# A change to a kernel

A Trainium2 kernel in raw Bass. Each change is traced through the code before it is run; then its result is given, and at the end why.

## The inputs

From the reference program:

~~~python
D_MODEL = 1024
BATCH = 1
SEQ = 1024
DEPTH = 1
HEAD_DIM = 64
CONV_WIDTH = D_MODEL // 2
CONV_K = 3
N_Q_HEADS = (D_MODEL // 2) // HEAD_DIM
N_KV_HEADS = 2
Q_PER_KV = N_Q_HEADS // N_KV_HEADS
ATTN_WIDTH = N_Q_HEADS * HEAD_DIM
KV_WIDTH = N_KV_HEADS * HEAD_DIM
MIX_WIDTH = CONV_WIDTH + ATTN_WIDTH
IN_WIDTH = 3 * CONV_WIDTH + ATTN_WIDTH + 2 * KV_WIDTH
WINDOW = 128
BLOCK = 128
N_BUCKETS = 32
MAX_DISTANCE = 128
N_EXPERTS = 32
TOP_K = 4
D_FF = D_MODEL
SWIGLU_LIMIT = 7.0
SWIGLU_ALPHA = 1.702
MOE_BLOCK = 128
EPS = 1e-5
kernel_name = "hymba_conv_swa_sink_t5_moe_block"
_drawn_inputs = setup_inputs
def setup_inputs(seed: int = 0) -> dict:
    key = jax.random.key(seed)
    ks = jax.random.split(key, 20)
    f32 = jnp.float32
    nrm = lambda k, shape, s: jax.random.normal(k, shape, f32) * s
    return {
        "x": nrm(ks[0], (BATCH, SEQ, D_MODEL), 1.0),
        "norm_mix": 1.0 + nrm(ks[1], (DEPTH, D_MODEL), 0.02),
        "w_in": nrm(ks[2], (DEPTH, D_MODEL, IN_WIDTH), D_MODEL ** -0.5),
        "b_in": nrm(ks[3], (DEPTH, IN_WIDTH), 0.02),
        "conv_w": nrm(ks[4], (DEPTH, CONV_K, CONV_WIDTH), CONV_K ** -0.5),
        "q_norm": 1.0 + nrm(ks[5], (DEPTH, HEAD_DIM), 0.02),
        "k_norm": 1.0 + nrm(ks[6], (DEPTH, HEAD_DIM), 0.02),
        "sinks": nrm(ks[7], (DEPTH, N_Q_HEADS), 1.0),
        "rel_bias": nrm(ks[8], (N_BUCKETS, N_Q_HEADS), 0.1),
        "out_norm_conv": 1.0 + nrm(ks[9], (DEPTH, CONV_WIDTH), 0.02),
        "out_norm_attn": 1.0 + nrm(ks[10], (DEPTH, ATTN_WIDTH), 0.02),
        "w_out": nrm(ks[11], (DEPTH, MIX_WIDTH, D_MODEL), MIX_WIDTH ** -0.5),
        "b_out": nrm(ks[12], (DEPTH, D_MODEL), 0.02),
        "norm_ffn": 1.0 + nrm(ks[13], (DEPTH, D_MODEL), 0.02),
        "w_router": nrm(ks[14], (DEPTH, D_MODEL, N_EXPERTS), D_MODEL ** -0.5),
        "b_router": nrm(ks[15], (DEPTH, N_EXPERTS), 0.01),
        "w1": nrm(ks[16], (DEPTH, N_EXPERTS, D_MODEL, 2 * D_FF), D_MODEL ** -0.5),
        "b1": nrm(ks[17], (DEPTH, N_EXPERTS, 2 * D_FF), 0.02),
        "w2": nrm(ks[18], (DEPTH, N_EXPERTS, D_FF, D_MODEL), D_FF ** -0.5),
        "b2": nrm(ks[19], (DEPTH, N_EXPERTS, D_MODEL), 0.02),
    }
def setup_inputs(seed=0):
    import zlib
    import numpy as np
    out = dict(_drawn_inputs(seed))
    spreads = {}
    factors = {'sinks': 5.325, 'b1': 6.852, 'b2': 7.921}
    for name, (base, spread) in spreads.items():
        noise = np.random.default_rng([zlib.crc32(name.encode()), seed]).standard_normal(out[name].shape)
        drawn = base * np.exp(spread * noise) if base else spread * noise
        out[name] = __import__('jax').numpy.asarray(drawn.astype(out[name].dtype))
    for name, factor in factors.items():
        out[name] = (out[name] * factor).astype(out[name].dtype)
    return out
~~~

## The kernel

This version passes the check below. Parts that the changes do not touch are left out, as marked.

~~~python
from contextlib import ExitStack
import numpy as np
import concourse.bass as bass
from concourse import mybir
ALU = mybir.AluOpType
ACT = mybir.ActivationFunctionType
F32 = mybir.dt.float32
BF16 = mybir.dt.bfloat16
I32 = mybir.dt.int32
U32 = mybir.dt.uint32
AX_X = mybir.AxisListType.X
P = 128
D = 1024
S = 1024
NB = S // P
KD = D // P
CW = 512
CC = CW // P
HD = 64
NH = 8
HALF = NH // 2
NKV = 2
AW = NH * HD
KVW = NKV * HD
# ... lines 25 to 28 left out
NE = 32
# ... lines 30 to 40 left out
PW = 256
# ... lines 42 to 46 left out
C_ID, C_TRI, C_IOTA, C_ONES, C_E, C_PART, C_TOK, C_HOT = 0, 128, 256, 512, 640, 672, 673, 721
# ... lines 48 to 74 left out
    def __init__(self, sem, unit=1, credit=0):
        self.sem, self.unit, self.credit = sem, unit, credit
# ... lines 77 to 79 left out
class Steps:
    def __init__(self, sem, per):
        self.sem, self.per, self.n = sem, per, 0
    def did(self, ins):
        ins.then_inc(self.sem, 1)
        self.n += 1
    def value(self, t):
        return t * self.per + self.n
# ... lines 88 to 91 left out
def head_of(s):
    return HALF * (s // HALF) + 2 * (s % 2) + s % HALF // 2
def mixer(nc, x_rows, out_rows, h2_rows, rel_rows, norm_mix, w_in, b_in, conv_w, q_norm, k_norm, sinks,
          rel_bias, out_norm_conv, out_norm_attn, w_out, b_out, norm_ffn, w_router, b_router, const,
          cst, tri_b, ones_b, picked, gates, before):
    ident = cst[:, C_ID:C_ID + P]
    with ExitStack() as ctx:
        def sb(name, shape, dt=F32):
            return ctx.enter_context(nc.sbuf_tensor(name, shape, dt))
        def ps(name, shape):
            return ctx.enter_context(nc.psum_tensor(name, shape, F32))
        all_sems = []
        def sem(name):
            all_sems.append(ctx.enter_context(nc.semaphore(name)))
            return all_sems[-1]
        credited = []
        def event(name, unit=1, credit=0):
            e = Event(sem(name), unit, credit)
            if credit:
                credited.append(e)
            return e
        w_in_sb = sb("w_in_sb", [P, KD, IN_W])
        w_out_sb = sb("w_out_sb", [P, KD, D])
        w_router_sb = sb("w_router_sb", [P, KD, NE])
        norm_ffn_row = sb("norm_ffn_row", [P, D])
# ... lines 117 to 121 left out
        attn_g_col = vectors[:, 36:40]
        q_norm_col = vectors[:, 40:41]
        k_norm_col = vectors[:, 41:42]
        b_qkv_row = sb("b_qkv_row", [P, AW + 2 * KVW])
        b_out_row = sb("b_out_row", [P, D])
        b_router_row = sb("b_router_row", [P, NE])
        q_scale_col = sb("q_scale_col", [P, 1])
        sink_row = sb("sink_row", [P, NH])
        rel_bias_sb = sb("rel_bias_sb", [NBUCKET, NH])
# ... lines 131 to 141 stand in the diff
        qk_sq = sb("qk_sq", [P, AW + KVW])
        qn = sb("qn", [P, AW])
        kn = sb("kn", [P, NKV, 2, HD])
        qT = sb("qT", [P, NH // 2, P])
        kT = sb("kT", [P, NKV, 2, P])
        v_keys = sb("v_keys", [P, 2, KVW])
        conv_u = sb("conv_u", [P, 2, P])
        conv_x = sb("conv_x", [P, CC, P + 2])
        conv_t = sb("conv_t", [P, 3, P])
        conv_y = sb("conv_y", [P, CC, P])
# ... lines 152 to 164 stand in the diff
        best_i = sb("best_i", [P, 8], U32)
        hot = sb("hot", [P, TOP_K, NE])
        hot_g = sb("hot_g", [P, TOP_K, NE])
        used = [0]
# ... lines 169 to 171 left out
        ss_x, ms_x, rstd_x = cols(1), cols(1), cols(1)
        ss_qk, ms_qk, rstd_qk = cols(NH + NKV), cols(NH + NKV), cols(NH + NKV)
        top, neg_top, sink_gap, sink_exp = cols(NH), cols(NH), cols(NH), cols(NH)
        row_sum, denom, rdenom = cols(NH), cols(NH), cols(NH)
        ss_ca, ms_ca, rstd_ca = cols(2), cols(2), cols(2)
        ss_f, ms_f, rstd_f = cols(1), cols(1), cols(1)
# ... lines 178 to 181 left out
        conv_ss = sb("conv_ss", [P, P])
        ps_q = ps("ps_q", [P, 512])
        ps_kv = ps("ps_kv", [P, 512])
        ps_c = ps("ps_c", [P, 2, 512])
        ps_s = ps("ps_s", [P, 2048])
# ... lines 187 to 192 stand in the diff
        qkv_w_loaded = [sem(f"qkv_w_loaded{i}") for i in range(2)]
        conv_w_loaded = [sem(f"conv_w_loaded{c}") for c in range(CC)]
        out_w_loaded = sem("out_w_loaded")
        cleared = sem("buffers_cleared")
# ... lines 197 to 207 left out
        x_squared = event("x_squared")
# ... lines 209 to 216 left out
        v_ready = event("v_ready")
# ... lines 218 to 222 left out
        conv_done = [event(f"conv_done{c}") for c in range(CC)]
        u_ready = [event(f"u_ready{c}") for c in range(CC)]
        conv_out = [event(f"conv_out{c}", 1, 1) for c in range(CC)]
        conv_squared = event("conv_squared")
        conv_scaled = event("conv_scaled")
        conv_summed = event("conv_summed")
        qk_turned = event("qk_turned")
        k_shifted = event("k_shifted")
        qT_ready = event("qT_ready")
        scored = [event(f"scored_{i}") for i in ("first", "second")]
# ... lines 233 to 246 stand in the diff
        res_loaded = event("res_loaded", 16)
        res_biased = event("res_biased")
        conv_mixed = event("conv_mixed")
        attn_mixed = event("attn_mixed")
        x1_ready = event("x1_ready", 1, 1)
        x1_squared = event("x1_squared")
# ... lines 253 to 258 left out
        parts_read = event("parts_read")
        conv_joined = event("conv_joined")
        routed = event("routed")
        logits_read = event("logits_read", 1, 1)
# ... lines 263 to 269 stand in the diff
        ctx.callback(clear_sems, nc, all_sems)
        block = ctx.enter_context(nc.Block())
        early = [
            (rel_const, const[:, C_HOT:C_W]),
            (rel_bias_sb[:], rel_bias),
            (sink_row[:], sinks[0].partition_broadcast(P)),
            (cst[:], const[:, 0:C_HOT]),
            (vector_rows[0:8, :], norm_mix.rearrange("o (k p) -> (o k) p", p=P)),
# ... lines 278 to 284 stand in the diff
            (vector_rows[41:42, HD:P], k_norm),
        ]
        late = [
            (b_out_row[:], b_out[0].partition_broadcast(P)),
# ... lines 289 to 293 left out
        def wait(eng, e, t):
            eng.wait_ge(e.sem, e.of(t))
        @block.sync
        def _(sp):
            w_rows = w_in[0].rearrange("(k p) n -> p k n", p=P)
            sp.dma_start(x_in[:], x_rows[0:P, :]).then_inc(x_loaded.sem, 16)
            for dst, src in early:
                sp.dma_start(dst, src).then_inc(early_loaded, 16)
            for i in range(2):
                part = slice(i * KD // 2, (i + 1) * KD // 2)
                sp.dma_start(w_in_sb[:, part, QKV0:IN_W], w_rows[:, part, QKV0:IN_W]).then_inc(qkv_w_loaded[i], 16)
            sp.dma_start(b_qkv_row[:], b_in[0, QKV0:IN_W].partition_broadcast(P)).then_inc(qkv_b_loaded, 16)
            sp.wait_ge(rel_made, 1)
            sp.dma_start(rel_rows, rel_row).then_inc(rel_stored, 16)
            def load_conv_w(c):
                for j in range(3):
                    first = j * CW + c * P
                    sp.dma_start(w_in_sb[:, :, first:first + P], w_rows[:, :, first:first + P]).then_inc(conv_w_loaded[c], 16)
            load_conv_w(0)
            sp.wait_ge(rel_stored, 16)
            slanted = bass.AP(tensor=rel_rows.tensor, offset=0, ap=[[1, P], [REL_W, NH], [1, 2 * P]])
            sp.dma_start(probs[:], slanted).then_inc(bias_loaded, 16)
            for c in range(1, CC):
# ... lines 317 to 323 stand in the diff
            def load_residual(t):
                wait(sp, x1_ready, t - 1)
                sp.dma_start(x_res[:], x_rows[bass.ds(t * P, P), :]).then_inc(res_loaded.sem, 16)
            with sp.Fori(0, NB - 1) as t:
# ... lines 328 to 331 left out
        def _(pool):
# ... lines 333 to 336 left out
            nc.gpsimd.memset(v_keys[:], 0.0).then_inc(cleared, 1)
# ... lines 338 to 341 left out
            def rsqrt(mean, t, src, dst, done):
                wait(pool, mean, t)
                nc.gpsimd.tensor_tensor(dst, src, minus_half[:, 0:src.shape[1]], ALU.pow).then_inc(done.sem, 1)
# ... lines 345 to 348 left out
            def add_taps_pool(t, c):
# ... lines 350 to 354 left out
                pool.wait_ge(pstep.sem, pstep.value(t))
                pstep.did(nc.gpsimd.tensor_tensor(conv_t[:, 1, :], conv_t[:, 2, :], conv_t[:, 1, :], ALU.add))
                pool.wait_ge(pstep.sem, pstep.value(t))
                nc.gpsimd.tensor_tensor(conv_t[:, 2, :], conv_t[:, 1, :], conv_t[:, 0, :], ALU.add).then_inc(tapped[c].sem, 1)
            def one_block(t, more, first=False):
# ... lines 360 to 362 left out
                if first:
                    wait(pool, biased[1], t)
                    nc.gpsimd.tensor_tensor(bias_all[:, :, 0:P], bias_prev[:],
                                            cst[:, C_ONES:C_ONES + P].unsqueeze(1).broadcast_to([P, NH, P]),
                                            ALU.mult).then_inc(bias_switched, 1)
                add_taps_pool(t, 3)
                for i in range(CC):
                    wait(pool, conv_out[i], t)
                wait(pool, conv_mixed, t - 1)
                nc.gpsimd.tensor_tensor(conv_s[:], conv_y[:], conv_g_col.unsqueeze(2).broadcast_to([P, CC, P]),
# ... lines 373 to 384 left out
                one_block(t, True)
            one_block(NB - 1, False)
        @block.scalar
# ... lines 388 to 394 stand in the diff
                wait(act, qk_ready, n)
                nc.scalar.activation(qk_sq[:], qk[:], ACT.Square).then_inc(qk_squared.sem, 1)
            def add_u_bias(t, c):
                wait(act, conv_done[c], t)
                if c < 2:
                    wait(act, conv_out[c + 2], t - 1)
                else:
# ... lines 402 to 407 stand in the diff
            square_qk(0)
            act.wait_ge(scale_made, 1)
# ... lines 410 to 416 stand in the diff
                nc.scalar.activation(kT[:, :, 1, :], ps_s[:, 512:512 + 2 * P].rearrange("p (v k) -> p v k", v=2),
# ... lines 418 to 439 stand in the diff
                for i in range(2):
                    wait(act, h2_turned[i], t)
                    nc.scalar.copy(h2T[:, 4 * i:4 * i + 4, :], ps_s[:, 512 * i:512 * i + 512].rearrange(
# ... lines 443 to 448 left out
                nc.scalar.activation(exp4, best[:, 0:TOP_K], ACT.Exp, bias=neg_best,
                                     accum_out=sum4).then_inc(best_exped.sem, 1)
# ... lines 451 to 455 left out
        def _(dve):
            def mean(ss, ms, width):
                return nc.vector.tensor_scalar(ms, ss, 1.0 / width, EPS, ALU.mult, ALU.add)
            def x_to_mean(n):
                wait(dve, x_squared, n)
                mean(ss_x, ms_x, D).then_inc(x_mean.sem, 1)
            def read_hT(n, i):
                wait(dve, x_turned[i], n)
                nc.vector.tensor_tensor(hT[:, 4 * i:4 * i + 4, :],
                                        ps_c[:, i, :].rearrange("p (k q) -> p k q", k=4),
                                        norm_mix_col[:, 4 * i:4 * i + 4].unsqueeze(2).broadcast_to([P, 4, P]),
                                        ALU.mult).then_inc(hT_ready[i].sem, 1)
            def read_qkv(n):
# ... lines 469 to 473 left out
                nc.vector.tensor_copy(v_keys[:, 0, :], v_keys[:, 1, :]).then_inc(v_shifted.sem, 1)
                wait(dve, v_shifted, n)
                nc.vector.tensor_tensor(v_keys[:, 1, :], ps_kv[:, KVW:2 * KVW], b_qkv_row[:, AW + KVW:],
                                        ALU.add).then_inc(v_ready.sem, 1)
            def norm_qk(n):
# ... lines 479 to 482 left out
                mean(ss_qk, ms_qk, HD).then_inc(qk_mean.sem, 1)
# ... lines 484 to 492 left out
            def gate_input(t, c):
                wait(dve, conv_done[c], t)
                wait(dve, u_ready[c], t)
                nc.vector.scalar_tensor_tensor(out=conv_x[:, c, 2:], in0=ps_c[:, c % 2, P:2 * P],
                                               scalar=b_in_col[:, CC + c:CC + c + 1], in1=conv_u[:, c % 2, :],
                                               op0=ALU.add, op1=ALU.mult).then_inc(gated[c].sem, 1)
            def add_taps(t, c):
                wait(dve, gated[c], t)
                then_wait(t, nc.vector.tensor_scalar(conv_t[:, 0, :], conv_x[:, c, 2:], conv_w_col[:, 2, c:c + 1],
                                                     None, ALU.mult))
                then_wait(t, nc.vector.scalar_tensor_tensor(
                    out=conv_t[:, 1, :], in0=conv_x[:, c, 1:P + 1], scalar=conv_w_col[:, 1, c:c + 1],
                    in1=conv_t[:, 0, :], op0=ALU.mult, op1=ALU.add))
                nc.vector.scalar_tensor_tensor(
                    out=conv_t[:, 2, :], in0=conv_x[:, c, 0:P], scalar=conv_w_col[:, 0, c:c + 1],
                    in1=conv_t[:, 1, :], op0=ALU.mult, op1=ALU.add).then_inc(tapped[c].sem, 1)
            def gate_output(t, c):
                wait(dve, tapped[c], t)
                nc.vector.scalar_tensor_tensor(out=conv_y[:, c, :], in0=ps_c[:, c % 2, 0:P], scalar=b_in_col[:, c:c + 1],
                                               in1=conv_t[:, 2, :], op0=ALU.add, op1=ALU.mult).then_inc(conv_out[c].sem, 1)
            def then_wait(t, ins):
                vstep.did(ins)
                dve.wait_ge(vstep.sem, vstep.value(t))
            def add_bias(t, i):
                part = slice(i * HALF, (i + 1) * HALF)
                nc.vector.tensor_tensor(probs[:, part, :], ps_heads[:, part, :], bias_all[:, part, :],
                                        ALU.add).then_inc(biased[i].sem, 1)
            def find_top(t, i):
                part = slice(i * HALF, (i + 1) * HALF)
                then_wait(t, nc.vector.tensor_tensor(top[:, part], denom[:, part], sink_slots[:, part], ALU.max))
# ... lines 523 to 528 stand in the diff
            nc.vector.tensor_copy(sink_slots[:].rearrange("p (g b a) -> p g b a", g=2, b=2),
                                  sink_row[:].rearrange("p (g a b) -> p g b a", g=2, b=2)).then_inc(slots_made, 1)
            nc.vector.tensor_copy(rel_bias_slots[:].rearrange("p (g b a) -> p g b a", g=2, b=2),
                                  rel_bias_sb[:].rearrange("p (g a b) -> p g b a", g=2, b=2)).then_inc(slots_made, 1)
            dve.wait_ge(rel_summed, 1)
            nc.vector.tensor_tensor(rel_row, ps_s[0:NH, 0:REL_W], rel_const[0:NH, REL_W:2 * REL_W],
                                    ALU.add).then_inc(rel_made, 1)
            dve.wait_ge(vectors_turned, 1)
            nc.vector.tensor_copy(vectors[:], ps_s[:, 512:554]).then_inc(vectors_ready, 1)
# ... lines 538 to 544 left out
            nc.vector.tensor_copy(bias_prev[:], ps_heads[:, :, 0:P]).then_inc(bias_flipped, 1)
            nc.vector.tensor_copy(bias_all[:, :, P:2 * P], ps_heads[:, :, P:2 * P]).then_inc(bias_flipped, 1)
            dve.wait_ge(bias_flipped, 2)
            nc.vector.tensor_copy(tri_b[:], cst[:, C_TRI:C_TRI + P])
            nc.vector.tensor_copy(ones_b[:], cst[:, C_ONES:C_ONES + P])
# ... lines 550 to 605 stand in the diff
                wait(dve, conv_mixed, t)
# ... lines 607 to 612 stand in the diff
                wait(dve, attn_mixed, t)
                nc.vector.scalar_tensor_tensor(out=x1[:], in0=ps_s[:, D:2 * D], scalar=rstd_ca[:, 1:2],
                                               in1=x1[:], op0=ALU.mult, op1=ALU.add).then_inc(x1_ready.sem, 1)
                if more:
                    read_hT(t + 1, 1)
                wait(dve, x1_squared, t)
                mean(ss_f, ms_f, D).then_inc(f_mean.sem, 1)
                wait(dve, f_rstd, t)
                nc.vector.scalar_tensor_tensor(out=h2[:], in0=x1[:], scalar=rstd_f, in1=norm_ffn_row[:],
# ... lines 622 to 633 left out
                then_wait(t, nc.vector.tensor_tensor(
                    hot[:], cst[:, C_E:C_E + NE].unsqueeze(1).broadcast_to([P, TOP_K, NE]),
                    best_f[:, 0:TOP_K].unsqueeze(2).broadcast_to([P, TOP_K, NE]), ALU.is_equal))
                then_wait(t, nc.vector.tensor_reduce(picked[:, bass.ds(t, 1), :].rearrange("p o e -> p (o e)"),
                                                     hot[:].rearrange("p k e -> p e k"), AX_X, ALU.max))
# ... lines 639 to 642 left out
                then_wait(t, nc.vector.reciprocal(rsum4, sum4))
                then_wait(t, nc.vector.tensor_scalar(gate4, exp4, rsum4, None, ALU.mult))
                then_wait(t, nc.vector.tensor_tensor(hot_g[:], hot[:], gate4.unsqueeze(2).broadcast_to([P, TOP_K, NE]),
# ... lines 646 to 654 left out
        def _(pe):
            def turn_x(n, i):
                for k in range(4 * i, 4 * i + 4):
                    last = pe.transpose(ps_c[:, i, (k % 4) * P:(k % 4 + 1) * P], xn[:, k * P:(k + 1) * P], ident)
                last.then_inc(x_turned[i].sem, 1)
            def project_q(n):
                for k in range(KD):
# ... lines 662 to 664 left out
                    pe.matmul(ps_q[:], hT[:, k, :], w_in_sb[:, k, QKV0:QKV0 + AW], start=(k == 0), stop=(k == KD - 1))
            def project_kv(n, ks=range(KD)):
                for k in ks:
                    last = pe.matmul(ps_kv[:, 0:2 * KVW], hT[:, k, :], w_in_sb[:, k, QKV0 + AW:IN_W],
# ... lines 669 to 671 left out
            def route_quarters(t):
                for r in range(2):
                    wait(pe, h2T_ready[r], t)
                    for g in range(4):
                        k = 4 * r + g
                        last = pe.matmul(ps_parts[g * NE:(g + 1) * NE, :], w_router_sb[:, k, :], h2T[:, k, :],
                                         start=(r == 0), stop=(r == 1), tile_position=(0, g * NE))
                last.then_inc(parts_routed.sem, 1)
            def project_conv(t, c, parts=range(3)):
                pe.wait_ge(conv_w_loaded[c], 48)
                for j in parts:
                    for k in range(KD):
                        first = j * CW + c * P
                        last = pe.matmul(ps_c[:, c % 2, j * P:(j + 1) * P], w_in_sb[:, k, first:first + P],
# ... lines 686 to 706 stand in the diff
                      start=True, stop=True).then_inc(rel_summed, 1)
            pe.transpose(ps_s[:, 512:554], vector_rows, ident[0:42, 0:42]).then_inc(vectors_turned, 1)
            wait(pe, x_normed, 0)
# ... lines 710 to 715 left out
            for i in range(4):
                last = pe.matmul(ps_s[:, i * 512:(i + 1) * 512], rel_const[:, 2 * REL_W:], probs[:, 2 * i:2 * i + 2, :].rearrange(
                    "p h k -> p (h k)"), start=True, stop=True)
# ... lines 719 to 725 stand in the diff
                    pe.transpose(ps_s[:, i * P:(i + 1) * P], qn[:, i * P:(i + 1) * P], ident)
                for i in range(NKV):
# ... lines 728 to 735 stand in the diff
                    h = head_of(s)
                    a = HD * (h % 2)
                    last = pe.matmul(ps_heads[:, s, :], qT[a:a + HD, h // 2, :],
                                     kT[a:a + HD, h // (NH // NKV), :, :].rearrange("p j k -> p (j k)"),
# ... lines 740 to 781 stand in the diff
                    project_q(t + 1)
                wait(pe, h2_ready, t)
                for i in range(2):
                    for k in range(4 * i, 4 * i + 4):
                        last = pe.transpose(ps_s[:, k * P:(k + 1) * P], h2[:, k * P:(k + 1) * P], ident)
# ... lines 787 to 794 left out
                last = pe.matmul(ps_route, route_parts[:], cst[:, C_STACK:C_STACK + NE], start=True, stop=True)
# ... lines 796 to 799 left out
def experts(nc, h2_rows, out_rows, w1, b1, w2, b2, cst, tri_b, ones_b, picked, gates, before):
    ident = cst[:, C_ID:C_ID + P]
    ones = cst[:, C_ONES:C_ONES + P]
# ... lines 803 to 806 left out
    with ExitStack() as ctx:
        def sb(name, shape, dt=F32):
            return ctx.enter_context(nc.sbuf_tensor(name, shape, dt))
        def ps(name, shape):
            return ctx.enter_context(nc.psum_tensor(name, shape, F32))
        def sem(name):
            return ctx.enter_context(nc.semaphore(name))
        credited = []
        def event(name, unit=1, credit=0):
            e = Event(sem(name), unit, credit)
            if credit:
                credited.append(e)
            return e
        def wait(eng, e, t):
            eng.wait_ge(e.sem, e.of(t))
# ... lines 822 to 867 left out
        earlier = sb("earlier", [P, P])
        order = sb("order", [P, P], BF16)
        ends = sb("ends", [1, len(SIZES)], I32)
        ended, started, first, held, size, past = (sb(n, [P, 1]) for n in ("ended", "started", "first", "held", "size", "past"))
# ... lines 872 to 889 left out
        rstep = Steps(sem("routing_step"), 0)
# ... lines 891 to 955 left out
        def _(sp):
            def load_pieces(i, e):
                w, first = (w1, 2 * i * PW) if 2 * i < P1 else (w2, (2 * i - P1) * PW)
                src = w[0, e, :, first:first + 2 * PW].rearrange("o (k p) f -> p (o k) f", p=P)
                sp.dma_start(w_slot[:, i, :, :], src).then_inc(w_loaded[i].sem, 16)
            sp.wait_ge(pool_moved.sem, 32)
            sp.wait_ge(rows_moved.sem, 16)
            wide, narrow_jobs = job_counts(sp)
            with sp.If(wide > 0):
                with sp.Fori(0, wide) as q:
                    e = expert_of(sp, q)
                    for i in range(LOADS):
                        wait(sp, w_used[i], q - 1)
                        load_pieces(i, bass.ds(e, 1))
            with sp.If(narrow_jobs > 0):
                with sp.Fori(0, narrow_jobs) as t:
                    q = t + wide
                    e = expert_of(sp, q)
                    for i in range(LOADS):
                        wait(sp, w_used[i], q - 1)
                        load_pieces(i, bass.ds(e, 1))
                        if i == W1_LOADS - 1:
                            wait(sp, hid_read[W1_LOADS - 1], t - 1)
                            src = b1[0, bass.ds(e, 1), :].rearrange("o f -> (o f)")
                            sp.dma_start(b1_row[:], src.partition_broadcast(P)).then_inc(b1_loaded.sem, 16)
                    wait(sp, out_read[1], t - 1)
                    src = b2[0, bass.ds(e, 1), :].rearrange("o f -> (o f)")
                    sp.dma_start(b2_row[:], src.partition_broadcast(P)).then_inc(b2_loaded.sem, 16)
        @block.gpsimd
        def _(pool):
            pool.dma_start(y_rows[0:NE, 0, :], b1[0, :, 0:D]).then_inc(pool_moved.sem, 16)
            pool.dma_start(y_rows[0:NE, 1, :], b1[0, :, D:2 * D]).then_inc(rows_moved.sem, 16)
# ... lines 988 to 1006 left out
            def get(done, i, n):
                nc.gpsimd.indirect_dma_start(
                    out=x_got[0:n, i, :], out_offset=None, in_=h2_rows,
                    in_offset=bass.IndirectOffsetOnAxis(ap=idx_next[0:n, i:i + 1], axis=0)).then_inc(done.sem, 16)
# ... lines 1011 to 1052 left out
        def _(act):
            nc.scalar.copy(iota_b[:], cst[:, C_IOTA:C_IOTA + CAP]).then_inc(counters_copied, 1)
            nc.scalar.copy(entry[:, :, 0], cst[:, C_TOK:C_TOK + NB]).then_inc(counters_copied, 1)
            nc.scalar.copy(entry[:, :, 1], cst[:, C_TOK + NB:C_TOK + 2 * NB]).then_inc(counters_copied, 1)
            for bank in ps_flat:
                nc.scalar.activation(bank, cst[:, 0:2 * CAP], ACT.Copy, scale=0.0).then_inc(units_cleared, 1)
            act.wait_ge(biases_read, 3)
            def wide_job(q):
# ... lines 1061 to 1068 left out
                for p in range(P1, PIECES):
                    wait(act, unit_done[p], q)
                    for u in range(2):
                        m = 2 * (p - P1) + u
                        last = nc.scalar.activation(yT[:, m, :], ps_unit[p % RING][:, u, :], ACT.Identity,
                                                    bias=b2_cur[:, m:m + 1])
# ... lines 1075 to 1092 left out
        def _(dve):
            v = nc.vector
            def then_wait(ins):
                rstep.did(ins)
                dve.wait_ge(rstep.sem, rstep.n)
# ... lines 1098 to 1105 left out
            def read_list(t):
# ... lines 1107 to 1112 left out
                v.tensor_reduce(gate_next[:], list_sb[:, :, 2:5], AX_X, ALU.add).then_inc(gate_summed.sem, 1)
            then_wait(v.scalar_tensor_tensor(out=token[:], in0=cst[:, C_TOK:C_TOK + NB], scalar=32.0,
# ... lines 1115 to 1123 left out
            then_wait(v.tensor_scalar(limits[:, 0, :], cst[:, C_IOTA:C_IOTA + last_size], float(SIZE_STEP), float(SIZES[0]),
                                      ALU.mult, ALU.add))
            then_wait(v.tensor_scalar(marks[:], cst[:, C_IOTA:C_IOTA + len(SIZES)], float(P),
# ... lines 1127 to 1140 left out
            then_wait(v.tensor_scalar(first[:], started[:], job, -float(CAP), ALU.subtract, ALU.mult))
            then_wait(v.scalar_tensor_tensor(out=junk_e[:, 2, :], in0=cst[:, C_E:C_E + NE], scalar=ended[:], in1=counts[:],
                                             op0=ALU.is_equal, op1=ALU.mult, accum_out=held[:]))
            then_wait(v.tensor_scalar(past[:], ended[:], NE - 0.5, 4096.0, ALU.is_gt, ALU.mult))
            then_wait(v.scalar_tensor_tensor(out=limits[:, 1, :], in0=limits[:, 0, :], scalar=first[:],
                                             in1=held[:].broadcast_to([P, last_size]), op0=ALU.add, op1=ALU.is_lt,
                                             accum_out=size[:]))
# ... lines 1148 to 1153 left out
            v.tensor_copy(fields[:, 2:3], first[:]).then_inc(fields_cast, 1)
            then_wait(v.tensor_tensor(other[:], counts[:].unsqueeze(1).broadcast_to([P, NB, NE]), rank[:], ALU.subtract))
            then_wait(v.tensor_tensor(other[:], other[:], token[:].unsqueeze(2).broadcast_to([P, NB, NE]), ALU.add))
# ... lines 1157 to 1162 left out
            v.tensor_scalar(order[:], cst[:, C_IOTA:C_IOTA + P], order_rank[:], None, ALU.is_equal).then_inc(order_ready, 1)
# ... lines 1164 to 1203 left out
            turned = ps_flat[0].rearrange("p (j u e) -> p j u e", u=2, e=NE)
            b1_units = b1T[:].rearrange("p (j u) e -> p j u e", u=2)
            v.tensor_copy(b1_units[:, :, 0, :], turned[:, :, 0, :]).then_inc(biases_read, 1)
            v.tensor_scalar(b1_units[:, :, 1, :], turned[:, :, 1, :], 1.0, None, ALU.add).then_inc(biases_read, 1)
# ... lines 1208 to 1244 left out
            def read_narrow_list(t):
# ... lines 1246 to 1250 left out
                v.tensor_reduce(gate_next[:, 0:1], list_sb[:, 0, 2:5], AX_X, ALU.add).then_inc(gate_summed.sem, 1)
# ... lines 1252 to 1313 left out
        def _(pe):
# ... lines 1315 to 1330 left out
            def piece(q, p, n):
# ... lines 1332 to 1335 left out
                first = p % 2 * PW
# ... lines 1337 to 1401 left out
            def biases():
                pe.wait_ge(pool_moved.sem, 32)
                pe.wait_ge(rows_moved.sem, 16)
                for m in range(2 * P1):
                    first = (m // 2) * PW + m % 2
# ... lines 1407 to 1443 left out
def program(nc, x, norm_mix, w_in, b_in, conv_w, q_norm, k_norm, sinks, rel_bias, out_norm_conv,
# ... lines 1445 to 1449 left out
    with ExitStack() as ctx:
        cst = ctx.enter_context(nc.sbuf_tensor("cst", [P, C_HOT], F32))
# ... lines 1452 to 1455 left out
        before = ctx.enter_context(nc.sbuf_tensor("before", [P, NB + 1, NE], BF16))
# ... lines 1457 to 1480 left out
~~~

## The check

Each version is built for the chip and then run in the instruction-level simulator with its race detector on. The run must end, and the outputs must be finite and agree with the reference within bounds. A version can fail by a data race, a semaphore race, a deadlock, NaN or inf, wrong values, a read of memory that it has not written, or a refusal by the build. The simulator fills memory that was never written with NaN and refuses most reads of bytes that still belong to an earlier tile.

## Change 1, to the kernel above

~~~diff
--- before.py
+++ after.py
@@ -131,11 +131,9 @@
         rel_bias_slots = sb("rel_bias_slots", [NBUCKET, NH])
         sink_slots = sb("sink_slots", [P, NH])
         minus_half = sb("minus_half", [P, NH + NKV])
-        bias_prev = sb("bias_prev", [P, NH, P])
         bias_all = sb("bias_all", [P, NH, 2 * P])
         x_in = sb("x_in", [P, D])
         x_res = sb("x_res", [P, D])
-        junk = sb("junk", [P, D])
         xn = sb("xn", [P, D])
         hT = sb("hT", [P, KD, P])
         qk = sb("qk", [P, AW + KVW])
@@ -152,13 +150,16 @@
         conv_sq = sb("conv_sq", [P, CC, P])
         conv_s = sb("conv_s", [P, CC, P])
         probs = sb("probs", [P, NH, 2 * P])
-        pT = sb("pT", [P, 2, 2 * P])
-        attn = sb("attn", [P, AW])
+        pT = sb("pT", [P, 2, 2, HALF * P])
+        diag = sb("diag", [P, NH, P])
+        attn_ss = sb("attn_ss", [P, P])
         attnT = sb("attnT", [P, CC, P])
         x1 = sb("x1", [P, D])
         h2 = sb("h2", [P, D])
         h2T = sb("h2T", [P, KD, P])
         small = sb("small", [P, 160])
+        bias_prev = h2[:].rearrange("p (h q) -> p h q", h=NH)
+        attn_sq = qk_sq[:, 0:AW].rearrange("p (c q) -> p c q", c=CC)
         rel_const = x1[:, 0:2 * REL_W + P]
         vector_rows = h2[0:42, 0:P]
         rel_row = h2T[:].rearrange("p k q -> p (k q)")[0:NH, 0:REL_W]
@@ -187,6 +188,7 @@
         ps_heads = ps_s[:].rearrange("p (h k) -> p h k", h=NH)
         ps_route = ps_s[:, 1024:1024 + NE]
         ps_parts = ps_s[:, 1536:1536 + P]
+        ps_turned = [[ps_q[:], ps_kv[:]], [ps_s[:, 1024:1536], ps_s[:, 1536:2048]]]
         early_loaded = sem("early_loaded")
         late_loaded = sem("late_loaded")
         qkv_b_loaded = sem("qkv_b_loaded")
@@ -233,14 +235,14 @@
         biased = [event(f"biased_{i}") for i in ("first", "second")]
         bias_switched = sem("bias_switched")
         neg_ready = [event(f"neg_ready_{i}") for i in ("first", "second")]
-        exped = [event(f"exped{h}") for h in range(NH)]
-        sink_exped = event("sink_exped")
-        p_turned = [event(f"p_turned{h}") for h in range(NH)]
-        pT_ready = [event(f"pT_ready{h}") for h in range(NH)]
-        av_done = [event(f"av_done{h}", 1, 1) for h in range(NH)]
-        attn_ready = event("attn_ready")
+        exped = [event(f"exped_{i}") for i in ("first", "second")]
+        diag_ready = [event(f"diag_ready_{i}") for i in ("first", "second")]
+        p_turned = [[event(f"p_turned_{i}{j}") for j in range(2)] for i in ("first", "second")]
+        pT_ready = [[event(f"pT_ready_{i}{j}") for j in range(2)] for i in ("first", "second")]
+        av_done = event("av_done")
         attn_squared = event("attn_squared")
-        attn_turned = event("attn_turned")
+        attn_joined = event("attn_joined")
+        attn_summed = event("attn_summed")
         attnT_ready = event("attnT_ready")
         ca_mean = event("conv_attn_mean")
         ca_rstd = event("conv_attn_rstd")
@@ -263,7 +265,7 @@
         stored = event("rows_stored", 32, 1)
         best_ready = event("best_ready")
         best_exped = event("best_exped")
-        vstep = Steps(sem("vector_step"), 21)
+        vstep = Steps(sem("vector_step"), 23)
         pstep = Steps(sem("pool_step"), 8)
         gated = [event(f"gated{c}") for c in range(CC)]
         tapped = [event(f"tapped{c}") for c in range(CC)]
@@ -278,7 +280,8 @@
             (vector_rows[8:20, :], b_in[:, 0:QKV0].rearrange("o (k p) -> (o k) p", p=P)),
             (vector_rows[20:32, :], conv_w.rearrange("o j (c p) -> (o j c) p", p=P)),
             (vector_rows[32:36, :], out_norm_conv.rearrange("o (k p) -> (o k) p", p=P)),
-            (vector_rows[36:40, :], out_norm_attn.rearrange("o (k p) -> (o k) p", p=P)),
+            (vector_rows[36:40, 0:HD], out_norm_attn[:, 0:AW // 2].rearrange("o (h d) -> (o h) d", d=HD)),
+            (vector_rows[36:40, HD:P], out_norm_attn[:, AW // 2:AW].rearrange("o (h d) -> (o h) d", d=HD)),
             (vector_rows[40:41, 0:HD], q_norm),
             (vector_rows[40:41, HD:P], q_norm),
             (vector_rows[41:42, 0:HD], k_norm),
@@ -317,7 +320,11 @@
                 load_conv_w(c)
             for dst, src in late:
                 sp.dma_start(dst, src).then_inc(late_loaded, 16)
-            sp.dma_start(w_out_sb[:], w_out[0].rearrange("(k p) n -> p k n", p=P)).then_inc(out_w_loaded, 16)
+            sp.dma_start(w_out_sb[:, 0:CC, :], w_out[0, 0:CW, :].rearrange("(k p) n -> p k n", p=P)).then_inc(out_w_loaded, 16)
+            for i in range(2):
+                first = CW + i * AW // 2
+                sp.dma_start(w_out_sb[i * HD:(i + 1) * HD, CC:, :],
+                             w_out[0, first:first + AW // 2, :].rearrange("(h d) n -> d h n", d=HD)).then_inc(out_w_loaded, 16)
             def load_block(n, rows):
                 wait(sp, x_normed, n)
                 sp.dma_start(x_in[:], rows).then_inc(x_loaded.sem, 16)
@@ -388,7 +395,7 @@
         def _(act):
             def prepare(n):
                 wait(act, x_loaded, n)
-                nc.scalar.activation(junk[:], x_in[:], ACT.Square, accum_out=ss_x).then_inc(x_squared.sem, 1)
+                nc.scalar.activation(xn[:], x_in[:], ACT.Square, accum_out=ss_x).then_inc(x_squared.sem, 1)
                 wait(act, x_rstd, n)
                 nc.scalar.activation(xn[:], x_in[:], ACT.Copy, scale=rstd_x).then_inc(x_normed.sem, 1)
             def square_qk(n):
@@ -402,6 +409,14 @@
                     wait(act, conv_out[c - 2], t)
                 nc.scalar.activation(conv_u[:, c % 2, :], ps_c[:, c % 2, 2 * P:3 * P], ACT.Identity,
                                      bias=b_in_col[:, 2 * CC + c:2 * CC + c + 1]).then_inc(u_ready[c].sem, 1)
+            def exp_half(t, i):
+                wait(act, neg_ready[i], t)
+                for h in range(HALF):
+                    s = HALF * i + h
+                    nc.scalar.activation(probs[:, s, :], probs[:, s, :], ACT.Exp, bias=neg_top[:, s:s + 1],
+                                         accum_out=row_sum[:, s:s + 1])
+                part = slice(i * HALF, (i + 1) * HALF)
+                nc.scalar.activation(sink_exp[:, part], sink_gap[:, part], ACT.Exp).then_inc(exped[i].sem, 1)
             prepare(0)
             act.wait_ge(vectors_ready, 1)
             nc.scalar.activation(q_scale_col[:], q_norm_col, ACT.Copy, scale=HD ** -0.5).then_inc(scale_made, 1)
@@ -410,7 +425,6 @@
             act.wait_ge(cleared, 6)
             def one_block(t, more):
                 add_u_bias(t, 0)
-                add_u_bias(t, 1)
                 wait(act, qk_turned, t)
                 nc.scalar.copy(kT[:, :, 0, :], kT[:, :, 1, :]).then_inc(k_shifted.sem, 1)
                 wait(act, k_shifted, t)
@@ -418,22 +432,20 @@
                                      ACT.Copy, scale=k_norm_col)
                 nc.scalar.activation(qT[:].rearrange("p h q -> p (h q)"), ps_s[:, 0:512],
                                      ACT.Copy, scale=q_scale_col[:]).then_inc(qT_ready.sem, 1)
+                add_u_bias(t, 1)
+                exp_half(t, 0)
                 add_u_bias(t, 2)
-                for s in range(NH):
-                    if s % HALF == 0:
-                        wait(act, neg_ready[s // HALF], t)
-                    nc.scalar.activation(probs[:, s, :], probs[:, s, :], ACT.Exp, bias=neg_top[:, s:s + 1],
-                                         accum_out=row_sum[:, s:s + 1]).then_inc(exped[s].sem, 1)
+                exp_half(t, 1)
                 add_u_bias(t, 3)
-                nc.scalar.activation(sink_exp, sink_gap, ACT.Exp).then_inc(sink_exped.sem, 1)
                 wait(act, conv_out[3], t)
                 nc.scalar.activation(conv_sq[:], conv_y[:], ACT.Square).then_inc(conv_squared.sem, 1)
                 if more:
                     prepare(t + 1)
-                wait(act, attn_ready, t)
-                nc.scalar.activation(junk[:, 0:AW], attn[:], ACT.Square, accum_out=ss_ca[:, 1:2]).then_inc(attn_squared.sem, 1)
+                wait(act, attnT_ready, t)
+                nc.scalar.activation(qk_sq[:, 0:AW], ps_c[:, 0, :],
+                                     ACT.Square).then_inc(attn_squared.sem, 1)
                 wait(act, x1_ready, t)
-                nc.scalar.activation(junk[:], x1[:], ACT.Square, accum_out=ss_f).then_inc(x1_squared.sem, 1)
+                nc.scalar.activation(h2[:], x1[:], ACT.Square, accum_out=ss_f).then_inc(x1_squared.sem, 1)
                 act.dma_start(out_rows[bass.ds(t * P, P), :], x1[:]).then_inc(stored.sem, 16)
                 wait(act, h2_ready, t)
                 act.dma_start(h2_rows[bass.ds(t * P, P), :], h2[:]).then_inc(stored.sem, 16)
@@ -523,6 +535,17 @@
                 nc.vector.tensor_tensor(sink_gap[:, part], sink_slots[:, part], top[:, part], ALU.subtract)
                 nc.vector.tensor_scalar(neg_top[:, part], top[:, part], -1.0, None,
                                         ALU.mult).then_inc(neg_ready[i].sem, 1)
+            def normalise(t, i):
+                part = slice(i * HALF, (i + 1) * HALF)
+                wait(dve, exped[i], t)
+                then_wait(t, nc.vector.tensor_tensor(denom[:, part], row_sum[:, part], sink_exp[:, part], ALU.add))
+                then_wait(t, nc.vector.reciprocal(rdenom[:, part], denom[:, part]))
+                nc.vector.tensor_tensor(diag[:, part, :], ident.unsqueeze(1).broadcast_to([P, HALF, P]),
+                                        rdenom[:, part].unsqueeze(2).broadcast_to([P, HALF, P]),
+                                        ALU.mult).then_inc(diag_ready[i].sem, 1)
+            def read_turned(t, i, j):
+                wait(dve, p_turned[i][j], t)
+                nc.vector.tensor_copy(pT[:, i, j, :], ps_turned[i][j]).then_inc(pT_ready[i][j].sem, 1)
             dve.wait_ge(cleared, 6)
             x_to_mean(0)
             dve.wait_ge(early_loaded, all_early)
@@ -550,56 +573,50 @@
             def one_block(t, more, first=False):
                 vstep.n = 0
                 then_wait(t, nc.vector.tensor_copy(conv_x[:, :, 0:2], conv_x[:, :, P:P + 2]))
-                for c in range(2):
-                    gate_input(t, c)
-                    add_taps(t, c)
-                    gate_output(t, c)
-                gate_input(t, 2)
+                gate_input(t, 0)
+                add_taps(t, 0)
+                gate_output(t, 0)
+                gate_input(t, 1)
                 wait(dve, scored[0], t)
                 if not first:
                     dve.wait_ge(bias_switched, 1)
-                wait(dve, av_done[NH - 1], t - 1)
                 add_bias(t, 0)
                 wait(dve, biased[0], t)
                 then_wait(t, nc.vector.tensor_reduce(denom[:, 0:HALF], probs[:, 0:HALF, :], AX_X, ALU.max))
                 wait(dve, scored[1], t)
                 add_bias(t, 1)
                 find_top(t, 0)
+                add_taps(t, 1)
+                gate_output(t, 1)
                 wait(dve, biased[1], t)
                 then_wait(t, nc.vector.tensor_reduce(denom[:, HALF:NH], probs[:, HALF:NH, :], AX_X, ALU.max))
                 find_top(t, 1)
+                normalise(t, 0)
+                gate_input(t, 2)
+                normalise(t, 1)
                 gate_output(t, 2)
-                for s in range(NH):
-                    wait(dve, p_turned[s], t)
-                    if s >= 2:
-                        wait(dve, av_done[s - 2], t)
-                    nc.vector.tensor_copy(pT[:, s % 2, :], (ps_q, ps_kv)[s % 2][:, 0:2 * P]).then_inc(pT_ready[s].sem, 1)
-                    if s == 2:
-                        gate_input(t, 3)
-                    elif s == 6:
-                        gate_output(t, 3)
-                wait(dve, sink_exped, t)
-                then_wait(t, nc.vector.tensor_tensor(denom, row_sum, sink_exp, ALU.add))
-                then_wait(t, nc.vector.reciprocal(rdenom.rearrange("p (g a b) -> p g b a", g=2, b=2),
-                                                   denom.rearrange("p (g b a) -> p g b a", g=2, b=2)))
+                gate_input(t, 3)
+                read_turned(t, 0, 0)
+                read_turned(t, 0, 1)
+                gate_output(t, 3)
+                read_turned(t, 1, 0)
+                read_turned(t, 1, 1)
                 if more:
                     x_to_mean(t + 1)
                 wait(dve, conv_squared, t)
                 nc.vector.tensor_reduce(conv_ss[:], conv_sq[:].rearrange("p c q -> p q c"), AX_X,
                                         ALU.add).then_inc(conv_joined.sem, 1)
-                wait(dve, av_done[NH - 1], t)
-                nc.vector.tensor_tensor(attn[:].rearrange("p (h d) -> p h d", d=HD),
-                                        ps_c[:, 0, :].rearrange("p (h d) -> p h d", d=HD),
-                                        rdenom.unsqueeze(2).broadcast_to([P, NH, HD]), ALU.mult).then_inc(attn_ready.sem, 1)
+                wait(dve, av_done, t)
+                nc.vector.tensor_tensor(attnT[:].rearrange("p (a b) q -> p a b q", b=2),
+                                        ps_c[:, 0, :].rearrange("p (a b q) -> p a b q", b=2, q=P),
+                                        attn_g_col.rearrange("p (b a) -> p a b", a=2).unsqueeze(3).broadcast_to([P, 2, 2, P]),
+                                        ALU.mult).then_inc(attnT_ready.sem, 1)
+                wait(dve, attn_squared, t)
+                nc.vector.tensor_reduce(attn_ss[:], attn_sq.rearrange("p c q -> p q c"), AX_X,
+                                        ALU.add).then_inc(attn_joined.sem, 1)
+                wait(dve, attn_summed, t)
                 wait(dve, conv_summed, t)
-                nc.vector.tensor_copy(ss_ca[:, 0:1], ps_kv[:, 2 * P:2 * P + 1]).then_inc(vstep.sem, 1)
-                vstep.n += 1
-                wait(dve, attn_turned, t)
-                nc.vector.tensor_tensor(attnT[:], ps_c[:, 1, :].rearrange("p (c q) -> p c q", c=CC),
-                                        attn_g_col.unsqueeze(2).broadcast_to([P, CC, P]),
-                                        ALU.mult).then_inc(attnT_ready.sem, 1)
-                dve.wait_ge(vstep.sem, vstep.value(t))
-                wait(dve, attn_squared, t)
+                then_wait(t, nc.vector.tensor_copy(ss_ca, ps_kv[:, 2 * P:2 * P + 2]))
                 mean(ss_ca, ms_ca, CW).then_inc(ca_mean.sem, 1)
                 if more:
                     read_hT(t + 1, 0)
@@ -607,6 +624,8 @@
                 wait(dve, ca_rstd, t)
                 wait(dve, res_biased, t)
                 wait(dve, stored, t - 1)
+                if first:
+                    dve.wait_ge(bias_switched, 1)
                 dve.wait_ge(late_loaded, all_late)
                 then_wait(t, nc.vector.scalar_tensor_tensor(out=x1[:], in0=ps_s[:, 0:D], scalar=rstd_ca[:, 0:1],
                                                             in1=x_res[:], op0=ALU.mult, op1=ALU.add))
@@ -686,21 +705,28 @@
                                          hT[:, k, :], start=(k == 0), stop=(k == KD - 1))
                 if parts[-1] == 2:
                     last.then_inc(conv_done[c].sem, 1)
-            def turn_p(t, s):
-                wait(pe, exped[s], t)
-                if s >= 2:
-                    wait(pe, pT_ready[s - 2], t)
+            def turn_p(t, i):
+                wait(pe, diag_ready[i], t)
                 for j in range(2):
-                    last = pe.transpose((ps_q, ps_kv)[s % 2][:, j * P:(j + 1) * P], probs[:, s, j * P:(j + 1) * P], ident)
-                last.then_inc(p_turned[s].sem, 1)
-            def attend(t, s):
-                h = head_of(s)
-                kv = h // (NH // NKV)
-                wait(pe, pT_ready[s], t)
+                    for h in range(HALF):
+                        s = HALF * i + h
+                        last = pe.matmul(ps_turned[i][j][:, h * P:(h + 1) * P], probs[:, s, j * P:(j + 1) * P], diag[:, s, :],
+                                         start=True, stop=True)
+                    last.then_inc(p_turned[i][j].sem, 1)
+            def attend(t):
+                wait(pe, v_ready, t)
+                wait(pe, conv_out[2], t)
                 for j in range(2):
-                    last = pe.matmul(ps_c[:, 0, h * HD:(h + 1) * HD], pT[:, s % 2, j * P:(j + 1) * P],
-                                     v_keys[:, j, kv * HD:(kv + 1) * HD], start=(j == 0), stop=(j == 1))
-                last.then_inc(av_done[s].sem, 1)
+                    for i in range(2):
+                        wait(pe, pT_ready[i][j], t)
+                    for i in range(2):
+                        last = pe.matmul(ps_c[i * HD:(i + 1) * HD, 0, :], v_keys[:, j, i * HD:(i + 1) * HD], pT[:, i, j, :],
+                                         start=(j == 0), stop=(j == 1), tile_position=(0, i * HD))
+                last.then_inc(av_done.sem, 1)
+            def sum_squares(t, joined, ss, i, done):
+                wait(pe, joined, t)
+                pe.matmul(ps_kv[:, 2 * P + i:2 * P + i + 1], ss[:], cst[:, C_ONES:C_ONES + 1],
+                          start=True, stop=True).then_inc(done.sem, 1)
             pe.wait_ge(early_loaded, all_early)
             pe.wait_ge(slots_made, 2)
             pe.matmul(ps_s[0:NH, 0:REL_W], rel_bias_slots[:], rel_const[0:NBUCKET, 0:REL_W],
@@ -719,7 +745,7 @@
             last.then_inc(bias_turned, 1)
             def one_block(t, more):
                 project_conv(t, 0)
-                project_conv(t, 1)
+                project_conv(t, 1, (0,))
                 wait(pe, qk_normed, t)
                 pe.wait_ge(bias_flipped, 2)
                 for i in range(NH // 2):
@@ -728,8 +754,7 @@
                     last = pe.transpose(ps_s[:, 512 + i * P:512 + (i + 1) * P],
                                         kn[:, i, :, :].rearrange("p j d -> p (j d)"), ident)
                 last.then_inc(qk_turned.sem, 1)
-                wait(pe, conv_out[0], t)
-                project_conv(t, 2)
+                project_conv(t, 1, (1, 2))
                 wait(pe, qT_ready, t)
                 wait(pe, logits_read, t - 1)
                 for s in (0, 2, 1, 3, 4, 6, 5, 7):
@@ -740,42 +765,33 @@
                                      start=True, stop=True)
                     if s % HALF == HALF - 1:
                         last.then_inc(scored[s // HALF].sem, 1)
+                wait(pe, conv_out[0], t)
+                project_conv(t, 2)
                 wait(pe, conv_out[1], t)
-                project_conv(t, 3, (0, 1))
-                turn_p(t, 0)
-                project_conv(t, 3, (2,))
-                for s in range(NH):
-                    if s + 1 < NH:
-                        turn_p(t, s + 1)
-                    if s == 0:
-                        wait(pe, conv_out[2], t)
-                        wait(pe, v_ready, t)
-                    attend(t, s)
+                project_conv(t, 3)
+                for i in range(2):
+                    turn_p(t, i)
+                attend(t)
                 wait(pe, conv_scaled, t)
                 wait(pe, biased[1], t)
-                pe.wait_ge(out_w_loaded, 16)
+                pe.wait_ge(out_w_loaded, 48)
                 for n in range(2):
                     for k in range(CC):
                         last = pe.matmul(ps_s[:, n * 512:(n + 1) * 512], conv_s[:, k, :],
                                          w_out_sb[:, k, n * 512:(n + 1) * 512], start=(k == 0), stop=(k == CC - 1))
                     if n == 0:
-                        wait(pe, conv_joined, t)
-                        pe.matmul(ps_kv[:, 2 * P:2 * P + 1], conv_ss[:], cst[:, C_ONES:C_ONES + 1],
-                                  start=True, stop=True).then_inc(conv_summed.sem, 1)
-                        wait(pe, attn_ready, t)
-                        wait(pe, conv_out[3], t)
-                        for c in range(CC):
-                            turned = pe.transpose(ps_c[:, 1, c * P:(c + 1) * P], attn[:, c * P:(c + 1) * P], ident)
-                        turned.then_inc(attn_turned.sem, 1)
+                        sum_squares(t, conv_joined, conv_ss, 0, conv_summed)
                 last.then_inc(conv_mixed.sem, 1)
+                sum_squares(t, attn_joined, attn_ss, 1, attn_summed)
+                wait(pe, attnT_ready, t)
                 if more:
                     wait(pe, x_normed, t + 1)
+                    wait(pe, conv_out[3], t)
                     turn_x(t + 1, 0)
-                wait(pe, attnT_ready, t)
                 for n in range(2):
                     for k in range(CC):
                         last = pe.matmul(ps_s[:, D + n * 512:D + (n + 1) * 512], attnT[:, k, :],
-                                         w_out_sb[:, CC + k, n * 512:(n + 1) * 512], start=(k == 0), stop=(k == CC - 1))
+                                         w_out_sb[:, CC + head_of(k), n * 512:(n + 1) * 512], start=(k == 0), stop=(k == CC - 1))
                 last.then_inc(attn_mixed.sem, 1)
                 if more:
                     turn_x(t + 1, 1)
~~~

### Trace

1. The hunks in order.
 - Buffers: `bias_prev` becomes a view of `h2`. `junk` and `attn` go. `pT` grows to [P,2,2,512]; `diag` and `attn_ss` are new; `attn_sq` views `qk_sq[:, 0:512]`.
 - PSUM: `ps_turned` names `ps_q`, `ps_kv` and the two upper banks of `ps_s`.
 - Events: the per-head `exped` becomes per-half, `p_turned` and `pT_ready` become per half and per `j`, and `av_done` becomes a single event. `av_done` loses its credit. `vstep` goes from 21 to 23.
 - Loads: `out_norm_attn` rows split into two DMAs, `w_out` into three.
 - ACT: squares go to `xn`, `qk_sq` and `h2`; `exp_half` is added.
 - DVE: `normalise` and `read_turned` are added, the conv work moves, and there is an extra `bias_switched` wait.
 - PE: `turn_p` multiplies by `diag`, `attend` writes transposed output, `sum_squares` is added.

2. Head mapping. `head_of(0..3)` = 0, 2, 1, 3, and slots 4..7 add 4.
 - `attend` puts half i at partitions 64i, slot h at columns 128h, with kv = i, which matches head//4.
 - The gain: slot 2a+b takes column 2b+a, so slots 0..3 take 0, 2, 1, 3. Row 36+h carries head h in columns 0:64 and head 4+h in 64:128.
 - The weights: `w_out_sb[i*64+d, CC+h]` holds row 512+256i+64h+d, read at `CC + head_of(k)`. All three agree.
 - The product `probs.T @ diag` gives probs[q,k]·rdenom[q], so values arrive normalised.

3. Sum of squares. `attn_ss[p,q]` adds four slots and the ones-matmul adds 128 partitions: 512 values per token, divided by `CW` = 512. The second start in `ps_kv` (column 257) clears bits, not the data in column 256; the Trainium skill's PSUM page says only bits are cleared. DVE waits on both sums before copying two columns.

4. `vstep` count. Shift 1, taps 2+2, reduces 2, `find_top` 2: 9. The old block then had denom, reciprocal, ss copy and x1 (13), leaving 8 in the tail to make 21. The new one has normalise 4, ss copy 1, x1 1: 15, plus the same 8 = 23. `out_w_loaded` 48 is three DMAs. The early list gains one entry; the line setting `all_early` is left out.

5. Can `h2` be overwritten while Pool still needs `bias_prev`? In block 0 Pool reads it after `biased[1]` and increments `bias_switched`. The first new writer is `activation(h2[:], x1[:], ACT.Square...)` after `x1_ready`, and DVE issues x1 only after `dve.wait_ge(bias_switched, 1)`. Going in, DVE has waited `vectors_turned`, so the PE read of `vector_rows` is over. In later blocks, `wait(dve, stored, t - 1)` before x1 covers the h2 store, and ACT itself waited `h2_turned[i]` of t-1. DVE's real h2 comes after `x1_squared`.

6. `xn` as scratch: does Square for t+1 hit PE still transposing xn of t? ACT has by then waited `conv_done` of t, whose matmuls need hT, which was read after `x_turned`. Between Square and Copy stands `wait(act, x_rstd, n)`.

7. `qk_sq`: does anyone still read or need it? DVE's reading for block t preceded `qk_normed`, hence `qk_turned`, which ACT waited. The next `square_qk(t+1)` needs `qk_ready` t+1, which the DVE raises after `wait(dve, attn_summed, t)`, itself downstream of `attn_joined`.

8. `ps_c` bank 0 has a sequence of users. `attend` waits `conv_out[2]`; DVE reads after `av_done`; ACT squares after `attnT_ready`, so no collision between those two. The overwrite is `turn_x(t + 1, 0)`, where PE names only `attnT_ready`, `x_normed` and `conv_out[3]`. Does it race ACT's square? Just before, `sum_squares(t, attn_joined, ...)` blocks PE, and DVE raises `attn_joined` after `wait(dve, attn_squared, t)`. That closes it. Bank 1 for `turn_x(t + 1, 1)` has `conv_out[3]`.

9. `ps_turned`. Half 0 overwrites `ps_q`/`ps_kv`; the last DVE reads there were `read_qkv(t)`, earlier in the strict-FIFO vector queue than `diag_ready[0]`. Half 1 overwrites columns 1024:2048, the scores of slots 4..7, read by `add_bias(t, 1)`, which DVE finished and waited as `biased[1]` before `diag_ready[1]`. `attend` waits all four `pT_ready` before `sum_squares` or the attention mix reuses the banks.

10. In `attend`, the two halves' groups are open at once in one bank. Half 1's start covers partitions 64:128, quadrants 2 and 3; half 0 lies in 0 and 1. Zero regions are per bank × quadrant, so neither clears the other. `route_quarters` uses the same column tiling at 32.

11. Removed waits. `av_done[NH-1]` of t-1 guarded `probs`; now PE reads of probs end at `p_turned`, awaited by all four `read_turned`. `pT` and `v_keys` are protected by `wait(dve, av_done, t)`, `diag` by `p_turned`, `attnT` by `attn_mixed`. `row_sum` and `neg_top` are held by `exped`/`neg_ready`; four unsignalled exps precede the signalling `sink_exp` on strict-FIFO ACT.

12. `conv_t` is shared by DVE and Pool. Pool's taps for 2 need `gated[2]`; `gate_input(t, 2)` stands after `gate_output(t, 1)`. `gate_input(t, 3)` stands after `gate_output(t, 2)`. Lines 350-354 and 360-362 are left out, but the printed order holds.

13. Deadlock run, block 0 then a middle block. PE: conv 0, part of conv 1, `qk_turned`, rest of conv 1. ACT: u0, kT/qT, u1. DVE: conv 0, `gate_input(1)`, then `scored[0]`, which PE reaches from `qT_ready` with no DVE help. `conv_out[0]` precedes PE's conv 2. ACT's exp 0 needs `neg_ready[0]`, before DVE's normalise 0; u2 needs conv 2; then exp 1. DVE asks `gate_input(2)` before normalise 1: same order as ACT. Conv 3 needs `conv_out[1]`, which is issued before either normalise. `conv_squared` and x Square come before DVE's waits for them; `attn_squared` follows `prepare(t+1)`, whose x_mean DVE has already issued. The last block skips the `more` branches without stranding a wait.

14. Space. Removed 12288 bytes, added 8192+4096+512 = 12800. Printed mixer buffers sum to about 205,460 bytes with `vectors` at 168; `cst` 2884, `before` 576, and the left-out `tri_b`, `ones_b`, `picked`, `gates` estimated near 2,560: about 211,500. The usable figure is about 212,992. Several small declarations are left out, so the total cannot be closed exactly; it appears to fit, narrowly.

15. Operands: the attnT multiply has one PSUM input and three free dims at most; GpSimd touches only SBUF; `diag` is fp32 throughout. No illegal operand appears.

16. Weighing: no fault found. The riskiest new access is `turn_x(t + 1, 0)` over the bank ACT is squaring, closed by PE's wait on `attn_joined`; next is `bias_prev` in `h2`, closed by `bias_switched` before x1. What remains is the narrow space total and the unprinted lines. The forecast is a pass.

Verdict before the run: it passes the check (chance of passing: 85 in 100).

### Result

The version passed the check. It also gave the right result on a Trainium2 chip.

## Why change 1 passed

A near version failed with a data race:

~~~text
PsumBankConflict: PSUM bank conflict (core 0): Activation READ(ps_c) and the earlier DVE READ(ps_c) both use PSUM bank 2, partitions 0-31, and nothing orders them: the earlier instruction is DVE instruction #58 and engine Activation is only synchronized with DVE instructions through #56.
Prior Instruction I-508 : DVE TensorTensor wait:S[av_done]>=1 out=[dt.float32@attnT_set:[[512, 128], [1, 512]]] in=[dt.float32@ps_c_set:[[1024, 128], [1, 512]], dt.float32@vectors_set+36:[[42, 128], [1, 2], [2, 2], [0, 128]]] op=AluOpType.mult  update:S[attnT_ready]++1
[cut]
~~~

From that version to this one:

~~~diff
--- before.py
+++ after.py
@@ -442,5 +442,5 @@
                 if more:
                     prepare(t + 1)
-                wait(act, av_done, t)
+                wait(act, attnT_ready, t)
                 nc.scalar.activation(qk_sq[:, 0:AW], ps_c[:, 0, :],
                                      ACT.Square).then_inc(attn_squared.sem, 1)
~~~

The change moves the attention squares from the SBUF tile `attn` to the PSUM bank `ps_c[:, 0, :]`, which DVE also reads for `attnT`. That shared bank is where it could most easily break. ACT's Square now stands behind `wait(act, attnT_ready, t)`, and DVE's multiply raises `attnT_ready` on completion, so the two reads cannot overlap.

The near version waited `av_done` there. DVE waits the same event before its own read, so one PE increment released both engines. The message names this pair: "Activation READ(ps_c) and the earlier DVE READ(ps_c)" on bank 2, with I-508 waiting `S[av_done]>=1` and raising `attnT_ready`. ACT was synchronised with DVE only through #56, while the read is #58.

The deciding rule comes from the message, and the Trainium skill's PSUM page agrees: two engines on one bank and quadrant collide even when both only read. That page reports error 1004 and mostly wrong data on trn2; the near version on a chip is not run.

The bank's next writer, `turn_x(t + 1, 0)`, follows PE's wait on `attn_joined`, which DVE raises after `attn_squared`. The old kernel squared `attn` in SBUF, so its ACT Square did not touch this bank.

The trace in hindsight. Step 8 decided it: "DVE reads after `av_done`; ACT squares after `attnT_ready`, so no collision between those two" is exactly the pair of the near version's message. Step 16 ranked the later overwrite by `turn_x` above that pair, and it is closed as stated.

Recounted: 23 steps (9+4+1+1+8), 12288 bytes removed against 12800 added, a printed sum of 205,460, and 4 × 128 = 512 squares.

The tail of 8 in step 4, the Pool taps in step 12 and the space estimate in step 14 rested partly on left-out lines. The passing run settles the doubt over space; the chip's right result supports the two column tiles of step 10.

To carry over. When a change makes a second engine read a PSUM bank that another engine already reads, check that one waits on the other's completion event, directly or through another engine. A shared producer event such as `av_done` releases both at once, and two reads of one bank and quadrant still collide.
